# A change to a kernel

A Trainium2 kernel in raw Bass. Each change is traced through the code before it is run; then its result is given, and at the end why.

## The inputs

From the reference program:

~~~python
D_MODEL = 1024
BATCH = 1
SEQ = 256
DEPTH = 1
CHUNK = 64
EPS = 1e-6
GLA_HEADS = 4
GLA_DK = 128
GLA_DV = 128
GLA_LOWRANK = 16
GLA_TAU = 16.0
GLA_QK = GLA_HEADS * GLA_DK
GLA_V = GLA_HEADS * GLA_DV
SGU_GROUPS = 4
SGU_GROUP_DIM = 128
SGU_BLOCK = 128
SGU_W = SGU_GROUPS * SGU_GROUP_DIM
PEER_HEADS = 8
PEER_DKEY = 256
PEER_NKEYS = 128
PEER_TOPK = 16
PEER_EXPERTS = PEER_NKEYS * PEER_NKEYS
PEER_TOKEN_BLOCK = 128
IN_COLS = (GLA_QK, GLA_QK, GLA_V, GLA_V, GLA_LOWRANK, SGU_W, SGU_W, D_MODEL, D_MODEL)
IN_WIDTH = sum(IN_COLS)
ATTN_HEADS = 8
ATTN_QK_DIM = 32
ATTN_V_DIM = 2 * ATTN_QK_DIM
ATTN_WIDTH = ATTN_HEADS * ATTN_V_DIM
Q_BLOCK = 128
SSM_HEADS = 16
SSM_HEAD_DIM = 64
SSM_WIDTH = SSM_HEADS * SSM_HEAD_DIM
SSM_GROUPS = 2
SSM_HEADS_PER_GROUP = SSM_HEADS // SSM_GROUPS
SSM_STATE = 128
CONV_WIDTH = 4
CHUNK_2 = 128
MIX_WIDTH = ATTN_WIDTH + SSM_WIDTH
D_FF = 2816
Q_COLS = ATTN_HEADS * 2 * ATTN_QK_DIM
K_COLS = ATTN_HEADS * 2 * ATTN_QK_DIM
def setup_inputs(seed=0):
    out = dict(first_inputs(seed))
    for name, value in second_inputs(seed + 1).items():
        if name != "x":
            out[name + "_2"] = value
    return out
def setup_inputs(seed=0):
    import zlib
    import numpy as np
    out = dict(_drawn_inputs(seed))
    spreads = {}
    factors = {'gla_norm_g': 7.925,
     'sgu_ln_g': 11.824,
     'sgu_ln_b': 11.82,
     'sgu_b': 8.311,
     'lambda_q1_2': 8.0,
     'lambda_k1_2': 6.248,
     'lambda_k2_2': 45.925,
     'attn_subln_g_2': 3.068,
     'conv_b_2': 3.429,
     'ffn2_post_g_2': 3.571,
     'norm2_g': 2.829}
    for name, (base, spread) in spreads.items():
        noise = np.random.default_rng([zlib.crc32(name.encode()), seed]).standard_normal(out[name].shape)
        drawn = base * np.exp(spread * noise) if base else spread * noise
        out[name] = __import__('jax').numpy.asarray(drawn.astype(out[name].dtype))
    for name, factor in factors.items():
        out[name] = (out[name] * factor).astype(out[name].dtype)
    return out
~~~

## The kernel

This version passes the check below. Parts that the changes do not touch are left out, as marked.

~~~python
import math
from contextlib import ExitStack
import concourse.bass as bass
from concourse import mybir
P = 128
T, D = 256, 1024
NT, NK = T // P, D // P
RING = 3
PART = 1024
ITEM = 2 * PART
NBUF = 3
EPS = 1e-6
# ... lines 13 to 20 left out
NF = FF // P
AT_H, AT_D, AT_V = 8, 32, 64
LAMBDA_INIT = 0.8 - 0.6 * math.exp(0.0)
SSM_H, SSM_G, SSM_P = 16, 2, 64
# ... lines 25 to 63 left out
def _part(main=None, other=None):
    global _parts, _counted
    if main is None and other is None:
        _counted += 1
        PART_END[_parts] = ("part_used", _counted)
    else:
        PART_END[_parts] = other or ("main", main)
    _parts += 1
# ... lines 72 to 75 left out
def _by_feature(a, b, wa, wb):
    _part(), _part(main=a), _use((a, wa)), _part(), _part(main=b), _use((b, wb))
def _by_token(a, b, who):
    _part(), _part(), _part(), _part(main=b), _use((a, who), (b, who))
_use(("alr", "dve"))
_by_feature("q0", "q1", "dve", "dve")
_use(("z0", "dve"), ("z1", "dve"))
_by_token("k0", "k1", "dve")
_by_token("v0", "v1", "dve")
_use(("d0", "act"), ("d1", "act"), ("tot", "act"))
_by_token("r0", "r1", "act")
_by_token("su0", "su1", "act")
_use(*[(f"kv{n}", "dve") for n in range(4)])
_by_token("sv0", "sv1", "act")
_use(*[(n, "dve") for n in ("oe0", "oo0", "oe1", "oo1")])
_by_token("ga00", "ga01", "act")
_by_token("ga10", "ga11", "act")
_use(("mx0", "dve"), ("mx1", "dve"))
_by_token("gb00", "gb01", "act")
_by_token("gb10", "gb11", "act")
assert _parts == S_WA
def _wide(name, count, order=range(4)):
    for _ in range(count - 1):
        _part()
    _part(main=f"{name}3")
    _use(*[(f"{name}{i}", "dve") for i in order])
BY_HALF = (0, 2, 1, 3)
_wide("pa", 4)
_wide("pb", 4, BY_HALF)
_by_token("ho0", "ho1", "dve")
_by_token("ho2", "ho3", "dve")
assert _parts == S_WQ
for _h in range(8):
    _part(), _part(main=f"wq{_h}"), _use((f"wq{_h}", "act"))
    if _h:
        _use((f"sc{_h - 1}", "act"))
_use(("sc7", "act"))
assert _parts == S_EXP
for _n in range(EARLY):
    _part(other=("h_done", _n + 1))
for _n in range(EARLY):
    _part(other=("a_used", _n + 1))
assert _parts == S_LATE and BESIDE % FOUR == 0 and EARLY % UN == 0 and (P - 2 - EARLY) % UN == 0
_part(other=("h_done", EARLY + 1)), _part(other=("h_done", EARLY + 2))
for _n in range(EARLY, P - 2):
    _part(other=("h_done", _n + 3)), _part(other=("a_used", _n + 1))
_part(other=("a_used", P - 1)), _part(main="ex3")
_use(*[(f"ex{i}", "dve") for i in BY_HALF])
# ... lines 124 to 134 stand in the diff
FFA_COUNT = _counted
_feed_forward(0, "fa")
_use(("dt", "dve"))
for _j in range(3):
    _by_feature(f"xb{2 * _j}", f"xb{2 * _j + 1}", "dve", "dve")
_by_feature("aq0", "aq1", "dve", "dve")
_use(("cum", "act"), *[(f"ss{i}", "act") for i in range(4)], ("cb", "dve"))
_by_feature("ak0", "ak1", "dve", "dve")
_use(*[(f"ss{i}", "act") for i in range(4, 8)])
for _r in range(4):
    _use(*[(f"at{i}", "dve") for i in range(4 * _r, 4 * _r + 4)])
    _part(main="av1" if _r == 3 else None)
_use(("av0", "act"), ("av1", "act"))
_by_token("zz0", "zz1", "act")
_use(("yd0", "dve"), ("yd1", "dve"), ("st0", "act"), ("st1", "act"))
_by_token("zz2", "zz3", "act")
_use(("yo0", "dve"), ("yo1", "dve"), ("ao0", "dve"), ("ao1", "dve"), ("yd2", "dve"), ("yd3", "dve"))
assert _parts == S_WM
_wide("wm", 12)
assert _parts == S_FFB
FFB_COUNT = _counted
_feed_forward(NF, "fb")
assert _parts == S_END
MAIN_AT = {name: i for i, (name, _) in enumerate(MAIN)}
OWN_BANK = {"av0": 4, "av1": 5, "wm0": 4, "wm1": 5}
MAIN_BANK, _n = [], 0
for _name, _ in MAIN:
    MAIN_BANK.append(OWN_BANK.get(_name, _n % 4))
    _n += _name not in OWN_BANK
I_G, I_PRE = EXP0 + FIRST // 2, EXP0 + EARLY // 2
def ring_of(n, turn, two, three):
    if n < two:
        return n % turn
    if n < three:
        return (two + (n - two) % 2) % turn
    return (two + (n - three)) % turn
PART_BUF = [ring_of(p, NBUF, S_G, S_PRE) for p in range(S_END)]
ITEM_SLOT = [ring_of(i, RING, I_G, I_PRE) for i in range(ITEMS)]
SPARE_BUF, SPARE_SLOT = (S_G + 2) % NBUF, (I_G + 2) % RING
def before_in(ring, n):
    return next((m for m in range(n - 1, -1, -1) if ring[m] == ring[n]), None)
T_PART = {"n1": -3, "ya": S_WA - 9, "yb": S_WA, "mg": S_WO - 1, "n2": S_WQ - 1, "idx": S_G - 2,
          "ffa": S_FFA - 2, "mix": S_MIX - 2, "dtt": S_MIX + 1, "xs": S_AK - 1, "bm": S_AK - 1, "pt": S_WM - 1, "att": S_WM - 1,
          "ssm": S_WM + 2, "ffb": S_FFB - 2}
# ... lines 179 to 199 left out
def program(nc, x, panels1, experts, ffa, panels2, ffb, cols, conv_cols, w_low, w_gate_up, w_sgu, k12, w_dt,
# ... lines 201 to 209 left out
    with ctx:
# ... lines 211 to 215 left out
        whi = sb("whi", [P, NBUF, PART], f32r)
        wlo = sb("wlo", [P, NBUF, PART], f32r)
# ... lines 218 to 277 left out
        WB1 = cut(NBUF * PART // 2).bitcast(bf16).rearrange("p (b n) -> p b n", b=NBUF)
# ... lines 279 to 308 left out
        YOFF = cut(D)
# ... lines 310 to 313 left out
        WD = cut(NK, SSM_H)
# ... lines 315 to 319 left out
        AMAX, ASUM = cut(16, 2), cut(16, 2)
# ... lines 321 to 334 left out
        HID, HAf = sel[:, 0:2], sel[:, 2]
        RSB, RSB2 = YOFF[:, 0:T], prf[:, 0:T]
# ... lines 337 to 347 left out
        dve_step, act_step, dve_hidden = sem("dve_step"), sem("act_step"), sem("dve_hidden")
# ... lines 349 to 368 left out
        gu_done, silu_done, fa_ready, fa_used = sem("gu_done"), sem("silu_done"), sem("fa_ready"), sem("fa_used")
# ... lines 370 to 414 left out
        def half(item, h):
            return raw[:, ITEM_SLOT[item], PART * h:PART * h + PART]
# ... lines 417 to 421 left out
        def wait_part_used(eng, p):
# ... lines 423 to 425 left out
            else:
                eng.wait_ge({"part_used": part_used, "h_done": h_done, "a_used": a_used, "gu_done": gu_done,
                             "fa_used": fa_used}[kind], n)
# ... lines 429 to 544 left out
        def _(pe):
            def transposes(stage, srcs, norm=None, waits=None, pieces=None, scales=None):
                for j in range((len(srcs) + 3) // 4):
# ... lines 548 to 551 left out
                    for n, (q, s) in enumerate(four[0::2] + four[1::2]):
# ... lines 553 to 556 left out
                        if scales is None:
                            last = pe.transpose(t_bank(stage, j)[:, P * q:P * q + P], s, ident[:, :])
                        else:
                            last = pe.matmul(t_bank(stage, j)[:, P * q:P * q + P], s, scales[:, q % 2, :], start=True,
                                             stop=True)
                    last.then_inc(t_done, 1)
            def tile_transposes(stage, src, arrive, scales=None):
# ... lines 564 to 566 left out
                for tt in range(NT):
                    for j in range(pairs):
                        arrive(tt, j // 2)
                        for q in range(2):
                            c = slice(P * (2 * q + tt), P * (2 * q + tt) + P)
                            k = 2 * j + q
                            if scales is None:
                                last = pe.transpose(t_bank(stage, j)[:, c], src[:, tt, P * k:P * k + P], ident[:, :])
                            else:
                                last = pe.matmul(t_bank(stage, j)[:, c], src[:, tt, P * k:P * k + P], scales[:, tt, :],
# ... lines 577 to 630 left out
            def last_two(outs, parts, acts, used, arrive=None):
# ... lines 632 to 636 left out
                v_part(outs, parts[0], acts[0], False, False, (3,))[-1].then_inc(used, 1)
# ... lines 638 to 779 left out
            tile_transposes("n2", X, lambda tt, hf: pe.wait_ge(norm_out, tt + 1), scales=DG)
# ... lines 781 to 874 left out
                for s in range(UN):
                    output(i * UN + s, S_PRE + s, i * UN + (S_PRE + s + 1), s % 2)
            for b in range(2):
                pe.wait_ge(part_lo, S_LATE + b + 1)
                hidden_wide(S_LATE + b, b)
            with pe.Fori(0, (P - 2 - EARLY) // UN, 1) as i:
                for s in range(UN):
                    expert(i * UN + (EARLY + s), S_LATE + 2 + 2 * s, s % 2)
            output(P - 2, S_EXP + 2 * P - 2, S_EXP + 2 * P - 1, 0)
            output(P - 1, S_EXP + 2 * P - 1, S_EXP + 2 * P, 1, stop=True)
            def feed_forward(s0, base, outs):
                fb = base
                def scales():
                    pe.wait_ge(rs_ready, 4 if base else 2)
                    spread_scales(1, bank(outs[3]))
                def gate_up(f, p, lo, b, wait_bank=True, spread=False):
                    if spread and base:
                        scales()
                    pe.wait_ge(part_lo, lo)
                    if wait_bank:
                        pe.wait_ge(fa_ready, f + (fb - 1))
                    u_wide(ps[:, 6 - 2 * b], p).then_inc(part_used, 1)
                    if spread and not base:
                        scales()
                    pe.wait_ge(part_lo, lo + 1)
                    u_wide(ps[:, 7 - 2 * b], p + 1).then_inc(gu_done, 1)
                def down(f, p, lo, b, start=False, stop=False):
                    pe.wait_ge(part_lo, lo)
                    pe.wait_ge(fa_ready, f + (fb + 1))
                    last = v_part([bank(name) for name in outs], p, hidden_acts(b), start, stop)
                    if stop:
                        for ins in last:
                            ins.then_inc(main_done, 1)
                    else:
                        last[-1].then_inc(fa_used, 1)
                for name in outs:
                    claim(pe, name)
                gate_up(0, s0, s0 + 1, 0, wait_bank=base > 0)
                def chunk(f, s, start=False):
                    gate_up(f + 1, s0 + 2 + 3 * s, f * 3 + (s0 + 3), (s + 1) % 2, wait_bank=not start,
                            spread=start)
                    down(f, s0 + 4 + 3 * s, f * 3 + (s0 + 5), s % 2, start=start)
                for f in range(2):
                    chunk(f, f, start=(f == 0))
# ... lines 919 to 929 stand in the diff
                        pe.wait_ge(fa_first, 2 if base else 1)
                    else:
                        pe.wait_ge(fa_ready, NF + fb)
                pe.wait_ge(part_lo, s0 + 3 * NF - 1)
                pe.wait_ge(fa_ready, NF - 1 + fb)
                last_two([bank(name) for name in outs], (s0 + 3 * NF - 2, s0 + 3 * NF - 1), (hidden_acts(0), hidden_acts(1)),
                         fa_used, last_hidden)
            transposes("ffa", tiles(X, NK), pieces=lambda n: read_out(pe, f"ex{BY_HALF[n]}"))
            new_stream("ffa")
            feed_forward(S_FFA, 0, [f"fa{i}" for i in range(4)])
            tile_transposes("mix", X, lambda tt, hf: pe.wait_ge(x_piece, 2 * tt + hf + 1))
            new_stream("mix")
            pe.wait_ge(small_split, 2)
            claim(pe, "dt")
            for k in range(NK):
                chunk_in(k)
                c = slice(SSM_H * k, SSM_H * k + P)
                last = products(bank("dt")[:, 0:T], (HAh[:, 0, c], HAl[:, 0, c]),
                                (XTh[:, k], XTl[:, k], XTh[:, k]), False, k == 0, k == NK - 1)
            last.then_inc(main_done, 1)
            claim(pe, "xb0")
            claim(pe, "xb2")
            for c in range(2):
                pe.wait_ge(part_lo, S_XB + c + 1)
                u_part(bank("xb0")[:, T * c:T * c + T], S_XB + c).then_inc(main_done if c else part_used, 1)
                if c == 0:
                    pe.wait_ge(rs_ready, 3)
                    spread_scales(1, bank("xb2"))
            read_out(pe, "dt")
            t_claim(pe, "dtt", 0)
            for tt in range(NT):
                last = pe.transpose(t_bank("dtt", 0)[:, SSM_H * tt:SSM_H * tt + SSM_H],
                                    DTT[0:SSM_H, P * tt:P * tt + P], ident[0:SSM_H, 0:SSM_H])
            last.then_inc(t_done, 1)
            for j in range(1, 6):
                by_feature([f"xb{j}"], S_XB + 2 * j)
            by_feature(["aq0", "aq1"], S_AQ)
            transposes("xs", [XBC[:, k, P * tt:P * tt + P] for k in range(8) for tt in range(NT)],
                       waits=lambda j: (conv_silu, j + 1))
            pe.wait_ge(conv_silu, 5)
            transposes("bm", [XBC[:, 8 + g, 0:P] for g in range(2)])
            pe.wait_ge(ad_ready, 1)
            pe.wait_ge(pool_const2, 9)
            claim(pe, "cum")
# ... lines 974 to 1056 left out
        def _(act):
            steps = [0]
            parts = [0]
            def split_to(p):
                for q in range(parts[0], p + 1):
                    round_part(act, q)
                parts[0] = max(parts[0], p + 1)
# ... lines 1064 to 1077 left out
            def link(ins):
                steps[0] += 1
                ins.then_inc(act_step, 1)
                act.wait_ge(act_step, steps[0])
# ... lines 1082 to 1232 left out
            def gate_scale(g, b):
                act.wait_ge(hot_ready, g + 1)
                for j in range(BY_ACT):
                    last = act.activation(ONE2[:, b, j, :], ONE2[:, b, j, :], ACT.Copy,
                                          scale=gT[:, bass.ds(g * ONES + j, 1)])
                last.then_inc(one_scaled, 1)
# ... lines 1239 to 1245 left out
            gate_scale(0, 0)
            split_to(S_G + 1)
            for g in range(1, FOUR):
# ... lines 1249 to 1251 left out
                gate_scale(g, g % 2)
            with act.Fori(1, BESIDE // FOUR, 1) as i:
                for s in range(FOUR):
# ... lines 1255 to 1260 left out
                    gate_scale(g, s % 2)
# ... lines 1262 to 1265 left out
            def expert_gelu(n, b):
                act.wait_ge(h_sum, n + (1 - EARLY))
                act.activation(HID[:, b, :], HID[:, b, :], ACT.Gelu_apprx_tanh).then_inc(gelu_done, 1)
# ... lines 1269 to 1294 left out
            warm_root(1)
            split_to(S_FFA + 1)
            stream_hi("ffa")
            split_to(S_FFA + 2)
            norm_squares(2, tiles, [lambda: read_out(act, "ex1"), lambda: read_out(act, "ex3")])
            norm_squares(3, [XN2[:, tt, :] for tt in range(NT)], [lambda: act.wait_ge(yf_ready, 1), lambda: act.wait_ge(yf_ready, 2)])
            norm_roots(2)
            split_to(S_FFA + 3)
            norm_roots(3)
            def mixing_loads():
                act.dma_start(PG, row_post[1:2, :].broadcast_to([P, D])).then_inc(post_in, 16)
                act.dma_start(WD, w_dt).then_inc(mix_in, 16)
                act.dma_start(CONV, conv_cols).then_inc(mix_in, 16)
                act.dma_start(SMALL, row_small.rearrange("(o a) n -> o a n", o=1).broadcast_to([P, 3, SSM_H]))\
                   .then_inc(mix_in, 16)
                act.dma_start(LAM, row_lam.rearrange("(o a) n -> o a n", o=1).broadcast_to([P, 4, AT_D]))\
                   .then_inc(mix_in, 16)
            def feed_forward(s0, base):
                def silu(f, b):
                    act.wait_ge(gate_sum, f + (base + 1))
                    act.activation(HID[:, b, :], HID[:, b, :], ACT.Silu).then_inc(silu_done, 1)
                used = NF - 1 if base else 0
                counted = FFB_COUNT if base else FFA_COUNT
                split_to(s0 + 4)
                silu(0, 0)
                split_to(s0 + 7)
                silu(1, 1)
                if base:
                    act.dma_start(PG, row_post[3:4, :].broadcast_to([P, D])).then_inc(post_in, 16)
                else:
                    mixing_loads()
                with act.Fori(1, NF // 2 - 2, 1) as i:
                    for s in range(2):
                        f, p = i * 2 + s, s0 + 2 + 3 * s
                        for j in range(3):
                            q = p + j
                            wait_loaded(act, item_of(q), i * 16)
                            if j == 0:
                                act.wait_ge(part_used, f + (counted + 1))
                            elif j == 1:
                                act.wait_ge(gu_done, f + (base + 1))
                            else:
                                act.wait_ge(fa_used, f + used)
                            act.activation(whi[:, buf(q), :], half(item_of(q), q % 2), ACT.Copy)\
# ... lines 1339 to 1352 stand in the diff
            products_of = lambda name: ([bank(f"{name}{i}") for i in range(4)],
                                        [lambda i=i: arrived(act, f"{name}{i}") for i in range(4)])
            warm_root(2)
            tile_stats(4, *products_of("fa"))
            split_to(S_MIX + 1)
            stream_hi("mix")
            norm_stats(5, tiles, [lambda: act.wait_ge(x_half, 2), lambda: act.wait_ge(x_new, 4)])
            act.dma_start(PG, row_post[2:3, :].broadcast_to([P, D])).then_inc(post_in, 16)
            def conv_first(j):
                split_to(S_XB + 2 * j + 4)
                read_out(act, f"xb{j}")
                for c in range(2 * j, 2 * j + 2):
                    last = act.activation(XBC[:, c, :], XRAW[:, c, CONVW - 1:], ACT.Identity,
                                          scale=CONV[:, c, CONVW - 1:CONVW], bias=CONV[:, c, CONVW:CONVW + 1])
                last.then_inc(conv_begun, 1)
            def conv_act(j):
                act.wait_ge(conv_out, j + 1)
                act.activation(XBC[:, 2 * j:2 * j + 2, :], XBC[:, 2 * j:2 * j + 2, :], ACT.Silu).then_inc(conv_silu, 1)
            def to_tokens(j):
                turned_pair("xs", j)
                b = t_bank("xs", j).rearrange("p (k t n) -> p t k n", k=2, t=NT)
                dst = XS[:, :, T * j:T * j + T].rearrange("p t (k n) -> p t k n", k=2)
                act.activation(dst, b, ACT.Copy).then_inc(t_read[(T_AT["xs"] + j) % 2], 1)
            conv_first(0)
            act.wait_ge(dt_abs, 1)
            link(act.activation(DU, DU, ACT.Exp, scale=-1.0))
            act.activation(SMALL[:, 1, :], SMALL[:, 1, :], ACT.Exp)
            act.wait_ge(lam_sum, 1)
            act.activation(LS[:, 2:4], LS[:, 0:2], ACT.Exp).then_inc(lam_exp, 1)
            act.activation(DU, DU, ACT.Ln, bias=1.0).then_inc(dt_ln, 1)
            conv_first(1)
            for j in range(2, 6):
                conv_first(j)
                conv_act(j - 2)
            conv_act(4)
            split_to(S_AQ + 3)
            conv_act(5)
            for j in range(4):
                to_tokens(j)
            turned_pair("bm", 0)
            act.activation(BM, t_bank("bm", 0)[:, 0:2 * P].rearrange("p (g n) -> p g n", g=2), ACT.Copy)\
               .then_inc(t_read[T_AT["bm"] % 2], 1)
            b = take("cum")
            read_done(act.activation(ECUM, b[:, 0:3 * SSM_H].rearrange("p (a h) -> p a h", a=3), ACT.Exp))
# ... lines 1397 to 1463 left out
        def _(dve):
            steps = [0]
            parts = [0]
            def split_to(p):
                for q in range(parts[0], p + 1):
                    if not pooled(q):
                        rest_part(dve, q)
                parts[0] = max(parts[0], p + 1)
# ... lines 1472 to 1485 left out
            def link(ins):
                steps[0] += 1
                ins.then_inc(dve_step, 1)
                dve.wait_ge(dve_step, steps[0])
# ... lines 1490 to 1565 left out
            def small_parts(src, n):
                w = src.rearrange("p k c -> p (k c)").unsqueeze(1).broadcast_to([P, n, P])
                hi, lo = (part[:, 0, 0:P * n].rearrange("p (a c) -> p a c", a=n) for part in (HAh, HAl))
                link(dve.tensor_copy(hi, w))
                dve.tensor_tensor(lo, w, hi.bitcast(f32), ALU.subtract).then_inc(small_split, 1)
# ... lines 1571 to 1573 left out
            small_parts(WL, 2)
# ... lines 1575 to 1785 left out
            def one_hots(g, b, first=False):
                hots(ONE2[:, b, 0:BY_ACT, :], i2T, g, BY_ACT).then_inc(hot_ready, 1)
                hots(ONE1[b], i1T, g, ONES)
                if not first:
# ... lines 1790 to 1797 left out
            for g in range(FOUR):
# ... lines 1799 to 1801 left out
                one_hots(g, g % 2, first=g == 0)
# ... lines 1803 to 1826 left out
            def early_hidden(n, b, wait_used=True, tile=slice(0, T)):
                if wait_used:
                    dve.wait_ge(a_used, n - 1)
                dve.tensor_copy(HAh[:, b, tile], G[:, n, tile]).then_inc(dve_hidden, 1)
                dve.wait_ge(dve_hidden, n + 1)
# ... lines 1832 to 1844 left out
            def hidden_sum(n, b):
                dve.wait_ge(h_done, n + 1)
                dve.tensor_reduce(HID[:, b, :], ps[:, 4 + b].rearrange("p (a t) -> p t a", a=2), AX, ALU.add)\
                   .then_inc(h_sum, 1)
            def expert_gate(n, b):
                dve.wait_ge(gelu_done, n + 1)
                dve.wait_ge(a_ready, n)
                dve.tensor_tensor(HAf, HID[:, b, :], G[:, n, :], ALU.mult).then_inc(dve_hidden, 1)
                dve.wait_ge(dve_hidden, n * 2 + (1 - EARLY))
                dve.wait_ge(a_used, n - 1)
                dve.tensor_copy(HAh[:, b, :], HAf).then_inc(dve_hidden, 1)
                dve.wait_ge(dve_hidden, n * 2 + (2 - EARLY))
                dve.tensor_tensor(HAl[:, b, :], HAf, HAh[:, b, :].bitcast(f32), ALU.subtract).then_inc(a_ready, 1)
# ... lines 1858 to 1863 left out
                split_to(S_EXP + 3 + 2 * n)
            with dve.Fori(1, (P - 2 - EARLY) // UN, 1) as i:
                for s in range(UN):
                    n, p = i * UN + (EARLY + s), S_LATE + 2 + 2 * s
                    for j in range(2):
                        dve.wait_ge(part_hi, n * 2 + (S_EXP + 3 + j))
                        dve.tensor_tensor(wlo[:, buf(p + j), :], half(item_of(p), j),
                                          whi[:, buf(p + j), :].bitcast(f32), ALU.subtract).then_inc(part_lo, 1)
                        if j == 0:
                            hidden_sum(n + 1, (s + 1) % 2)
                            expert_gate(n, s % 2)
            parts[0] = S_EXP + 2 * P - 2
            split_to(S_EXP + 2 * P - 2)
            hidden_sum(P - 1, 1)
            expert_gate(P - 2, 0)
            split_to(S_EXP + 2 * P - 1)
            expert_gate(P - 1, 1)
            split_to(S_FFA)
            for i in BY_HALF:
                tt, hf = i // 2, i % 2
                b = arrived(dve, f"ex{i}")
                xp = X[:, tt, 512 * hf:512 * hf + 512]
                read_done(dve.tensor_tensor(xp, xp, b, ALU.add))
            read_out(dve, "ex3")
            dve.sem_inc(x_new, 1)
            split_to(S_FFA + 1)
            stream_lo("ffa")
            split_to(S_FFA + 2)
            dve.wait_ge(final_in, 16)
            for tt in range(NT):
                dve.tensor_tensor(XN2[:, tt, :], X[:, tt, :], FG, ALU.mult).then_inc(yf_ready, 1)
            def first_scales():
                norm_root(2)
                mean, first, second = nst[:, 1, 4:6], nst[:, 0, 8:10], nst[:, 1, 8:10]
                link(dve.tensor_tensor(mean, first, first, ALU.mult))
                dve.wait_ge(norm_sq, sum(NORM_PARTS[:4]))
                dve.tensor_tensor(mean, mean, nst[:, 1, 0:2], ALU.mult).then_inc(norm_ms, 1)
                norm_root(3)
                dve.tensor_tensor(second, second, first, ALU.mult).then_inc(rs_ready, 1)
            def feed_forward(s0, base):
                used = NF - 1 if base else 0
                def hidden_step(f, n):
                    dve.wait_ge(dve_hidden, f * 5 + (2 * P + 5 * base - EARLY + n))
                def gate_reduce(f, b):
# ... lines 1908 to 1915 stand in the diff
                    gate_scale(f, b)
                def up_reduce(f, b, wait_used=True):
                    if wait_used or f or base:
# ... lines 1919 to 1955 stand in the diff
                       .then_inc(fa_ready, 1)
                split_to(s0 + 2)
                if base:
                    norm_root(7)
                    dve.sem_inc(rs_ready, 1)
                    split_to(s0 + 3)
                gate_reduce(0, 0)
                up_reduce(0, 0, wait_used=False)
                if not base:
                    first_scales()
                    split_to(s0 + 3)
                dve.wait_ge(rs_spread, 4 if base else 2)
                spread = bank("fb3" if base else "fa3")[:, 0:T]
                gate_scale(0, 0, spread)
                link(dve.tensor_copy(RSB, spread))
                up_scale(0, 0, wait_used=False)
                split_to(s0 + 4)
                if not base:
                    for tt, done in enumerate((x_half, x_new)):
                        dve.tensor_scalar(X[:, tt, :], XN2[:, tt, :], nst[:, 0, 8 + tt:9 + tt], None, ALU.mult)\
                           .then_inc(done, 1)
                split_to(s0 + 5)
                gate_add(1, 1)
                split_to(s0 + 7)
                times_up(1, 1, wait_used=False)
                with dve.Fori(1, NF // 2 - 2, 1) as i:
                    for s in range(2):
                        f, p = i * 2 + s, s0 + 2 + 3 * s
                        for j in range(3):
                            q = p + j
                            dve.wait_ge(part_hi, f * 3 + (s0 + 3 + j))
                            dve.tensor_tensor(wlo[:, buf(q), :], half(item_of(q), q % 2),
                                              whi[:, buf(q), :].bitcast(f32), ALU.subtract).then_inc(part_lo, 1)
                            if j == 0:
                                gate_add(f, s)
                        times_up(f, s)
# ... lines 1992 to 2019 stand in the diff
            split_to(S_XB + 2)
            dve.wait_ge(rs_spread, 3)
            link(dve.tensor_copy(RSB2, bank("xb2")[:, 0:T]))
            dve.wait_ge(mix_in, 16 * 4)
            b = take("dt")
            read_done(dve.tensor_tensor(DTT[0:SSM_H, :], b[0:SSM_H, 0:T], RSB2[0:SSM_H, :], ALU.mult))
            turned_pair("dtt", 0)
            link(dve.tensor_tensor(DT, t_bank("dtt", 0)[:, 0:2 * SSM_H].rearrange("p (t h) -> p t h", t=NT),
                                   SMALL[:, 0, :].unsqueeze(1).broadcast_to([P, NT, SSM_H]), ALU.add))
            dve.sem_inc(t_read[T_AT["dtt"] % 2], 1)
            dve.scalar_tensor_tensor(DU, DT, -1.0, DT, ALU.mult, ALU.max).then_inc(dt_abs, 1)
            link(dve.tensor_scalar(DT, DT, 0.0, None, ALU.max))
            lam = LAM.rearrange("p (a b) n -> p a b n", a=2)
            link(dve.tensor_tensor(lam[:, :, 0, :], lam[:, :, 0, :], lam[:, :, 1, :], ALU.mult))
            dve.tensor_reduce(LS[:, 0:2], lam[:, :, 0, :], AX, ALU.add).then_inc(lam_sum, 1)
            two = RSB2.unsqueeze(1).broadcast_to([P, 2, T])
            def conv_rows(j):
                b = take(f"xb{j}")
                read_done(dve.tensor_tensor(XRAW[:, 2 * j:2 * j + 2, CONVW - 1:], b.rearrange("p (c t) -> p c t", c=2),
                                            two, ALU.mult))
                split_to(S_XB + 2 * j + 4)
            def conv(j):
                read_out(dve, f"xb{j}")
                dve.wait_ge(conv_begun, j + 1)
                for w in range(CONVW - 1):
                    for c in range(2 * j, 2 * j + 2):
                        ins = dve.scalar_tensor_tensor(XBC[:, c, :], XRAW[:, c, w:w + T], CONV[:, c, w:w + 1],
                                                       XBC[:, c, :], ALU.mult, ALU.add)
                    if w < CONVW - 2:
                        link(ins)
                ins.then_inc(conv_out, 1)
            dve.wait_ge(pool_const2, 9)
            conv_rows(0)
            conv(0)
            split_to(S_XB + 5)
            conv_rows(1)
            conv(1)
            split_to(S_XB + 7)
            dve.wait_ge(dt_ln, 1)
            link(dve.tensor_tensor(DT, DT, DU, ALU.add))
            ins = dve.scalar_tensor_tensor(AD, DT, -1.0, SMALL[:, 1, :].unsqueeze(1).broadcast_to([P, NT, SSM_H]),
                                           ALU.mult, ALU.mult)
            ins.then_inc(ad_ready, 1)
            dve.wait_ge(lam_exp, 1)
# ... lines 2064 to 2118 left out
            def normalise(r):
# ... lines 2120 to 2122 left out
                second = ASUM[:, four, :].rearrange("p (h b) t -> p h b t", b=2)[:, :, 1, :]
                link(dve.tensor_scalar(second, second, LS[:, 5:6], None, ALU.mult))
# ... lines 2125 to 2183 left out
            after("yd3")
            link(dve.tensor_tensor(XS[:, 1, :], XS[:, 1, :], YOFF, ALU.add))
            split_to(S_WM + 3)
            dve.tensor_tensor(XS[:, 1, :], XS[:, 1, :], Z[:, 1, :], ALU.mult).then_inc(ssm_gated, 1)
            dve.wait_ge(ssm_sq, 2)
            rs = head_scale(3, 4, 512)
            for g in range(2):
                for tt in range(NT):
                    y = XS[:, tt, 512 * g:512 * g + 512]
                    dve.tensor_scalar(y, y, rs[:, 2 * tt + g:2 * tt + g + 1], None, ALU.mult).then_inc(ssm_y, 1)
            split_to(S_WM + 4)
            stream_lo("ssm")
            split_to(S_FFB)
            post_norm(6, [f"wm{i}" for i in range(4)], 2)
            stream_lo("ffb")
            feed_forward(S_FFB, NF)
            post_norm(8, [f"fb{i}" for i in range(4)], 3)
def kernel(**inputs):
    import numpy as np
    import concourse.bacc as bacc
    from concourse.bass_utils import run_bass_kernel_spmd as run
    a = {k: np.asarray(v) for k, v in inputs.items()}
    def items(parts):
        return parts.reshape(-1, 2, P, PART).transpose(0, 2, 1, 3).reshape(-1, P, ITEM)
    def tok(w):
        return items(w.reshape(4, 2, P, 512).transpose(0, 2, 1, 3).reshape(4, P, PART))
    def feat(w):
        return items(w.reshape(NK, P, 4, P).transpose(2, 1, 0, 3).reshape(4, P, PART))
    def wide(w):
        return items(w.reshape(4, P, D))
    def features(v, n):
        return v.reshape(n, P).T
    w_in = a["w_in"][0]
    at1 = {"q": 0, "k": 512, "v": 1024, "r": 1536, "su": 2064, "sv": 2576, "ga0": 3088, "ga1": 3600, "gb0": 4112,
           "gb1": 4624}
    p1 = [(feat if n == "q" else tok)(w_in[:, c:c + 512]) for n, c in at1.items()]
    p1 += [wide(a["w_branch_a"][0]), wide(a["w_branch_b"][0])]
    p1 += [tok(a["w_out"][0][:, 512 * j:512 * j + 512]) for j in range(2)]
    p1 += [feat(a["peer_wq"][0][:, 512 * j:512 * j + 512]) for j in range(4)]
    u = a["peer_u"][0].reshape(P, P, NK, P).transpose(1, 3, 2, 0).reshape(P, P, PART)
    v = a["peer_v"][0].reshape(P, P, D).transpose(1, 0, 2)
    between = np.stack([u[EARLY + 2:], v[EARLY:-2]], axis=1).reshape(-1, P, PART)
    experts = items(np.concatenate([u[:EARLY], v[:EARLY], u[EARLY:EARLY + 2], between, v[-2:]]))
    def ffn(n):
# ... lines 2228 to 2235 stand in the diff
    p2 += [wide(a["w_out_2"][0][512 * j:512 * j + 512]) for j in range(3)]
    cols = np.concatenate([
        features(a["norm1_g"][0], 8), features(a["norm2_g"][0], 8), features(a["gla_norm_g"][0], 4),
        features(a["ffn1_pre_g_2"][0], 8), features(a["mix_pre_g_2"][0], 8), features(a["ffn2_pre_g_2"][0], 8),
        np.tile(a["attn_subln_g_2"][0], 2)[:, None], features(a["ssm_norm_g_2"][0], 8),
        a["sgu_b"][0].T, features(a["final_g"], 8)], axis=1)
    conv_cols = np.concatenate([a["conv_w_2"][0].reshape(CONVW, XC, P).transpose(2, 1, 0),
                                a["conv_b_2"][0].reshape(XC, P).T[:, :, None]], axis=2)
    arrays = {
        "x": a["x"], "panels1": np.concatenate(p1), "experts": experts, "ffa": ffn(1), "panels2": np.concatenate(p2),
        "ffb": ffn(2), "cols": cols, "conv_cols": conv_cols,
        "w_low": w_in[:, 2048:2064].reshape(NK, P, LOWR).transpose(1, 0, 2),
        "w_gate_up": np.concatenate([a["w_gate_up"][0], a["b_gate"]]),
        "w_sgu": a["sgu_w"][0].transpose(2, 0, 1),
        "k12": np.stack([a["peer_k1"][0].T, a["peer_k2"][0].T], axis=1),
        "w_dt": w2[:, 4096:4112].reshape(NK, P, SSM_H).transpose(1, 0, 2),
        "row_ln": np.concatenate([a["sgu_ln_g"], a["sgu_ln_b"]]),
        "row_post": np.stack([a["final_g"], a["ffn1_post_g_2"][0], a["mix_post_g_2"][0], a["ffn2_post_g_2"][0]]),
        "row_small": np.concatenate([a["dt_bias_2"], a["a_log_2"], a["d_skip_2"]]),
        "row_lam": np.concatenate([a[f"lambda_{n}_2"] for n in ("q1", "k1", "q2", "k2")]),
    }
    arrays = {f"in_{n}": np.ascontiguousarray(v) for n, v in arrays.items()}
    nc = bacc.Bacc("TRN2", target_bir_lowering=False, num_devices=1)
    args = [nc.dram_tensor(n, v.shape, mybir.dt.from_np(v.dtype), kind="ExternalInput").ap()
            for n, v in arrays.items()]
    out = nc.dram_tensor("out", (1, T, D), mybir.dt.float32, kind="ExternalOutput").ap()
    program(nc, *args, out)
    r = run(nc, [arrays], core_ids=[0])
    return r.results[0]["out"]
~~~

## The check

Each version is built for the chip and then run in the instruction-level simulator with its race detector on. The run must end, and the outputs must be finite and agree with the reference within bounds. A version can fail by a data race, a semaphore race, a deadlock, NaN or inf, wrong values, a read of memory that it has not written, or a refusal by the build. The simulator fills memory that was never written with NaN and refuses most reads of bytes that still belong to an earlier tile.

## Change 1, to the kernel above

~~~diff
--- before.py
+++ after.py
@@ -124,11 +124,12 @@
 def _feed_forward(base, last):
     _part(), _part(other=("gu_done", base + 1))
     used = (NF - 1) * (base > 0)
-    for f in range(NF - 3):
+    for f in range(NF - 4):
         _part(), _part(other=("gu_done", base + f + 2)), _part(other=("fa_used", used + f + 1))
-    for f in (NF - 2, NF - 1):
+    for f in range(NF - 3, NF):
         _part(), _part(other=("gu_done", base + f + 1))
-    _part(other=("fa_used", used + NF - 2)), _part(other=("fa_used", used + NF - 1))
+    for f in range(NF - 4, NF - 1):
+        _part(other=("fa_used", used + f + 1))
     _part(main=last + "3")
     _use(*[(f"{last}{i}", "dve") for i in range(4)])
 assert _parts == S_FFA
@@ -919,11 +920,12 @@
                 with pe.Fori(1, (NF - 4) // 2, 1) as i:
                     for s in range(2):
                         chunk(i * 2 + s, s)
-                chunk(NF - 4, 0)
-                for b in range(2):
-                    p = s0 + 3 * NF - 7 + 2 * b
-                    gate_up(NF - 2 + b, p, p + 1, b)
-                down(NF - 3, s0 + 3 * NF - 3, s0 + 3 * NF - 2, 1)
+                for f in range(NF - 3, NF):
+                    p = s0 + 3 * NF - 10 + 2 * (f - NF + 3)
+                    gate_up(f, p, p + 1, f % 2)
+                for f in range(NF - 4, NF - 2):
+                    p = s0 + 3 * NF - 4 + f - NF + 4
+                    down(f, p, p + 1, f % 2)
                 def last_hidden(tt):
                     if tt == 0:
                         pe.wait_ge(part_lo, s0 + 3 * NF)
@@ -1339,14 +1341,15 @@
                                .then_inc(part_hi, 1)
                         silu(f, s)
                 parts[0] = s0 + 3 * NF - 10
-                split_to(s0 + 3 * NF - 8)
+                split_to(s0 + 3 * NF - 9)
                 silu(NF - 4, 0)
-                split_to(s0 + 3 * NF - 6)
+                split_to(s0 + 3 * NF - 7)
                 silu(NF - 3, 1)
-                split_to(s0 + 3 * NF - 3)
+                split_to(s0 + 3 * NF - 4)
                 silu(NF - 2, 0)
+                split_to(s0 + 3 * NF - 2)
+                silu(NF - 1, 1)
                 split_to(s0 + 3 * NF - 1)
-                silu(NF - 1, 1)
                 if not base:
                     split_to(S_MIX)
             feed_forward(S_FFA, 0)
@@ -1908,8 +1911,8 @@
                     dve.wait_ge(gu_done, f + (base + 1))
                     dve.tensor_reduce(HID[:, b, :], ps[:, 6 - 2 * b].rearrange("p (a t) -> p t a", a=2), AX, ALU.add)\
                        .then_inc(dve_hidden, 1)
-                def gate_scale(f, b, scales=RSB):
-                    hidden_step(f, 1)
+                def gate_scale(f, b, scales=RSB, reduced=1):
+                    hidden_step(f, reduced)
                     dve.tensor_tensor(HID[:, b, :], HID[:, b, :], scales, ALU.mult).then_inc(gate_sum, 1)
                 def gate_add(f, b):
                     gate_reduce(f, b)
@@ -1919,37 +1922,36 @@
                         dve.wait_ge(fa_ready, f + base)
                     dve.tensor_reduce(HAf, ps[:, 7 - 2 * b].rearrange("p (a t) -> p t a", a=2), AX, ALU.add)\
                        .then_inc(dve_hidden, 1)
-                def up_scale(f, b, wait_used=True):
+                def up_product(f, b):
                     hidden_step(f, 2)
                     dve.tensor_tensor(HAf, HAf, RSB, ALU.mult).then_inc(dve_hidden, 1)
                     hidden_step(f, 3)
                     dve.wait_ge(silu_done, f + (base + 1))
                     dve.tensor_tensor(HAf, HID[:, b, :], HAf, ALU.mult).then_inc(dve_hidden, 1)
+                def up_parts(f, b, wait_used=True, copied=5):
                     hidden_step(f, 4)
                     if wait_used:
                         dve.wait_ge(fa_used, f + (used - 1))
                     dve.tensor_copy(HAh[:, b, :], HAf).then_inc(dve_hidden, 1)
-                    hidden_step(f, 5)
+                    hidden_step(f, copied)
                     dve.tensor_tensor(HAl[:, b, :], HAf, HAh[:, b, :].bitcast(f32), ALU.subtract)\
                        .then_inc(fa_ready, 1)
+                def up_scale(f, b, wait_used=True):
+                    up_product(f, b)
+                    up_parts(f, b, wait_used)
                 def times_up(f, b, wait_used=True):
                     up_reduce(f, b, wait_used)
                     up_scale(f, b, wait_used)
                 def last_times_up(f, b):
                     up_reduce(f, b)
+                    up_product(f, b)
                     split_to(s0 + 3 * NF - 1)
-                    hidden_step(f, 2)
-                    dve.tensor_tensor(HAf, HAf, RSB, ALU.mult).then_inc(dve_hidden, 1)
-                    hidden_step(f, 3)
-                    dve.wait_ge(silu_done, f + (base + 1))
+                    hidden_step(f, 4)
                     dve.wait_ge(fa_used, f + (used - 1))
                     first, second = slice(0, P), slice(P, T)
-                    link(dve.tensor_tensor(HAf[:, first], HID[:, b, first], HAf[:, first], ALU.mult))
                     link(dve.tensor_copy(HAh[:, b, first], HAf[:, first]))
                     dve.tensor_tensor(HAl[:, b, first], HAf[:, first], HAh[:, b, first].bitcast(f32), ALU.subtract)\
                        .then_inc(fa_first, 1)
-                    dve.tensor_tensor(HAf[:, second], HID[:, b, second], HAf[:, second], ALU.mult).then_inc(dve_hidden, 1)
-                    hidden_step(f, 4)
                     dve.tensor_copy(HAh[:, b, second], HAf[:, second]).then_inc(dve_hidden, 1)
                     hidden_step(f, 5)
                     dve.tensor_tensor(HAl[:, b, second], HAf[:, second], HAh[:, b, second].bitcast(f32), ALU.subtract)\
@@ -1992,28 +1994,32 @@
                 parts[0] = s0 + 3 * NF - 10
                 split_to(s0 + 3 * NF - 10)
                 gate_add(NF - 4, 0)
+                split_to(s0 + 3 * NF - 9)
+                times_up(NF - 4, 0)
                 split_to(s0 + 3 * NF - 8)
-                times_up(NF - 4, 0)
+                gate_add(NF - 3, 1)
                 split_to(s0 + 3 * NF - 7)
-                gate_add(NF - 3, 1)
+                times_up(NF - 3, 1)
                 split_to(s0 + 3 * NF - 6)
-                times_up(NF - 3, 1)
-                split_to(s0 + 3 * NF - 4)
                 gate_add(NF - 2, 0)
+                split_to(s0 + 3 * NF - 5)
+                up_reduce(NF - 2, 0)
+                up_product(NF - 2, 0)
                 split_to(s0 + 3 * NF - 3)
-                times_up(NF - 2, 0)
+                gate_reduce(NF - 1, 1)
+                gate_scale(NF - 1, 1, RSB, reduced=0)
                 split_to(s0 + 3 * NF - 2)
-                gate_add(NF - 1, 1)
+                up_parts(NF - 2, 0, copied=6)
                 last_times_up(NF - 1, 1)
                 if not base:
                     split_to(S_MIX)
             feed_forward(S_FFA, 0)
             dve.wait_ge(mix_in, 16 * 4)
-            dve.wait_ge(fa_used, NF - 1)
-            small_parts(WD, 2)
             dve.wait_ge(x_half, 1)
             dve.wait_ge(x_new, 3)
             post_norm(4, [f"fa{i}" for i in range(4)], 1)
+            dve.wait_ge(fa_used, NF - 1)
+            small_parts(WD, 2)
             stream_lo("mix")
             norm_root(5)
             dve.sem_inc(rs_ready, 1)
@@ -2228,8 +2234,8 @@
         gu = np.stack([a[f"ffn{n}_w_{w}_2"][0].reshape(NK, P, NF, P).transpose(2, 1, 0, 3).reshape(NF, P, PART)
                        for w in ("gate", "up")], axis=1)
         down = a[f"ffn{n}_w_down_2"][0].reshape(NF, 1, P, D)
-        steps = np.concatenate([gu[1:-2], down[:-3]], axis=1).reshape(-1, P, PART)
-        return items(np.concatenate([gu[0], steps, gu[-2], gu[-1], down[-3:, 0]]))
+        steps = np.concatenate([gu[1:-3], down[:-4]], axis=1).reshape(-1, P, PART)
+        return items(np.concatenate([gu[0], steps, gu[-3:].reshape(-1, P, PART), down[-4:, 0]]))
     w2 = a["w_in_2"][0]
     at2 = {"aq": 0, "ak": 512, "av": 1024, "xbc0": 2560, "xbc1": 3072, "xbc2": 3584, "z0": 1536, "z1": 2048}
     p2 = [(feat if n[0] in "xa" and n != "av" else tok)(w2[:, at2[n]:at2[n] + 512]) for n in PANELS2[:8]]
~~~

### Trace

1. The diff, in order.
 - `_feed_forward` table: chunks `NF-3` to `NF-4`, three trailing gate/up pairs, then downs closed by `fa_used`.
 - PE tail: gate/up for `NF-3..NF-1`, then downs `NF-4`, `NF-3`, then `last_two`. Touches banks 4 to 7, `gu_done`, `part_used`, `fa_used`.
 - ACT tail: new `split_to` limits around four `silu` calls.
 - DVE helpers: `gate_scale` gets `reduced`; `up_scale` splits into `up_product` and `up_parts`; `last_times_up` multiplies whole HAf.
 - DVE tail: hidden `NF-2` is held in HAf across the gate of `NF-1`.
 - `small_parts(WD, 2)` moves behind `post_norm(4)`.
 - Host packing of `steps`, `gu[-3:]`, `down[-4:]`.

2. Part table, NF = 2816/128 = 22. First pair: offsets 0, 1. Chunks f = 0..17 hold gate f+1, up f+1, down f: offsets 2..55. Pairs 19, 20, 21 take 56..61. Downs 18..21 take 62..65. The total is 66, as before (2+57+4+3). Gates counted by `part_used`: 1+18+3 = 22, against 1+19+2 = 22, so FFB_COUNT keeps its value. Packing: `gu[0]` 2, `gu[1:-3]` with `down[:-4]` 18×3 = 54, then 6 and 4. `down[-4:, 0]` is (4, P, 1024). Data order and table agree.

3. PE. The Fori runs i = 1..8, f = 2..17, so chunk 17 issues gate 18. Then f = 19: p = s0+3·22-10 = s0+56, b = 1; f = 20: s0+58, b = 0; f = 21: s0+60, b = 1. Downs: f = 18 at s0+62, f = 19 at s0+63; `last_two` uses s0+64 and s0+65. Matches step 2. `fa_used` for downs 0..19 is 20, and `last_two` adds the 21st, equal to `used = NF - 1` for the second block.

4. Can PE overwrite PSUM that DVE still reads? `gate_up` waits `fa_ready, f + (fb - 1)`. Gate 20 writes banks 6 and 7 after count 19, which hidden 18 gives after both its reduces. Gate 21 writes 4 and 5 after count 20, hidden 19. Hidden 20's reduces read 6 and 7, untouched by then; downs write the `fa` banks. `gate_reduce(21)` waits gu_done 22. Closed by the `fa_ready` waits in `gate_up`.

5. Does delaying down 18 until after up 21 make a circle? The consecutive ring at this end reuses a buffer after three parts.
 - ACT 56, 57 need gate 18, up 18. `silu(18)` needs `gate_add(18)`, which DVE does after part 56. DVE `times_up(18)` waits fa_used 17, down 16.
 - ACT 58 needs down 17, whose hidden 17 was made in the loop. ACT 59 needs gate 19 (lo of 56, hidden 17). `silu(19)`: DVE reaches `gate_add(19)` after 58, and up 19 has lo of 57.
 - DVE `times_up(19)` needs fa_used 18, down 17, which precedes gate 19 on PE.
 - ACT 60, 61, 62 need up 19, gate 20, up 20. Gate 20 needs hidden 18; up 20 needs lo of 59. Neither needs `silu(20)`, which follows them.
 - DVE: lo 60, `gate_add(20)`, lo 61, `up_reduce(20)` (fa_ready 20), `up_product(20)` after `silu(20)`.
 - ACT 63, 64 need gate 21 and up 21: lo 60, lo 61, hidden 19, all earlier. `silu(21)` needs gate_sum 22.
 - DVE: lo 62, 63, then `gate_reduce(21)` and its scale, then lo 64.
 - `up_parts(20)` waits fa_used 19, down 18, which has hidden 18 and lo 62. Hidden 20 then allows `up_reduce(21)` at fa_ready 21.
 - Part 65 needs down 18. The final copy waits fa_used 20, down 19, with lo 63 and hidden 19 present.
 Every wait points backwards; no circle.

6. Do the `dve_hidden` counts survive the interleave? Drop the constant base. Before hidden 20 the count is 100. Gate reduce 101, up reduce 102, products 103, 104. `gate_reduce(21)` makes 105, and `hidden_step(21, 0)` = 105 is met by exactly that increment. `up_parts(20)`: `hidden_step(20, 4)` = 104 is already passed; the copy makes 106 and `copied=6` waits 106. `up_reduce(21)` gives 107, step 2 = 107; 108, step 3; 109, step 4 = 109; the second-half copy 110, step 5 = 110. Five per hidden still, so the next block's `5 * base` holds. All increments come from DVE, whose queue the Trainium skill (PSUM page) calls strict FIFO, so the thresholds cannot be met out of turn.

7. Is HAf overwritten while held? Between `up_product(20)` and `up_parts(20)` DVE writes `wlo` and `HID[:, 1]`. HAf is `sel[:, 2]`, HID is `sel[:, 0:2]`: disjoint. `up_reduce(21)` rewrites HAf only after fa_ready 21, the completion of hidden 20's subtraction. `HID[:, 1]` was last read by hidden 19's product, finished by its step 4.

8. The Trainium skill's VectorE page warns that a same-engine read after write is stale without a wait. In `last_times_up`, the full product is followed by `hidden_step(f, 4)` before the copies; the first copy is in `link`, whose `dve_step` wait precedes the subtraction; the second copy has step 5. `fa_first` follows the first HAl write, `fa_ready` the second. Covered. HAh slot 1 is protected by fa_used 20, and slot 0 by 19.

9. `small_parts(WD, 2)` writes `part[:, 0, 0:256]` of HAh and HAl, slot 0 only. `fa_used, NF - 1` moves with it: down 20 has read slot 0 by then, and down 21 reads slot 1. `mix_in` remains in front. PE waits `small_split, 2` only after transposes fed by `x_piece`; does `post_norm(4)` need that PE step? Nothing printed makes it so; its body is left out. No printed line touches HAh between.

10. First trips: `gate_scale(0, 0, spread)` keeps `reduced=1`; `up_scale(0, 0, wait_used=False)` passes that flag to `up_parts`. ACT and DVE Foris still end at f = 17, offset 55, matching `parts[0] = s0 + 3 * NF - 10`. The loader and `pooled` are left out; the DVE Fori splits the feed-forward parts of its own trips itself and item counts are unchanged.

11. The riskiest access is hidden 20 held in HAf while the counter runs on; `copied=6` and `reduced=0` give the exact counts, and `up_reduce`'s fa_ready wait guards the buffer. No fault was found in the counts, buffers, banks or packing. The remaining doubt lies in the omitted lines of `post_norm` and the loaders. The forecast is that the version passes.

Verdict before the run: it passes the check (chance of passing: 88 in 100).

### Result

The version passed the check. It also gave the right result on a Trainium2 chip.

## Why change 1 passed

A near version deadlocked:

~~~text
DeadlockException: Deadlock detected!
simulate(): machine quiescent with 8 timeline(s) still parked — deadlock:
  Core 0: DVE waits for an instruction of its own.
  The program has branches, so an instruction said to be still to come may never run.
  Core 0: DVE is stuck at I-9137 (TensorTensor, kernel.py:1916): dve_hidden (Sem123) is 295 and must be >= 296. DVE I-9142 (TensorCopy, kernel.py:1935) would add 1, but comes 3 instructions after this wait, on the same engine; 44 more instructions would add to it.
[cut]
~~~

From that version to this one:

~~~diff
--- before.py
+++ after.py
@@ -1912,6 +1912,6 @@
                     dve.tensor_reduce(HID[:, b, :], ps[:, 6 - 2 * b].rearrange("p (a t) -> p t a", a=2), AX, ALU.add)\
                        .then_inc(dve_hidden, 1)
-                def gate_scale(f, b, scales=RSB):
-                    hidden_step(f, 1)
+                def gate_scale(f, b, scales=RSB, reduced=1):
+                    hidden_step(f, reduced)
                     dve.tensor_tensor(HID[:, b, :], HID[:, b, :], scales, ALU.mult).then_inc(gate_sum, 1)
                 def gate_add(f, b):
@@ -1929,10 +1929,10 @@
                     dve.wait_ge(silu_done, f + (base + 1))
                     dve.tensor_tensor(HAf, HID[:, b, :], HAf, ALU.mult).then_inc(dve_hidden, 1)
-                def up_parts(f, b, wait_used=True):
+                def up_parts(f, b, wait_used=True, copied=5):
                     hidden_step(f, 4)
                     if wait_used:
                         dve.wait_ge(fa_used, f + (used - 1))
                     dve.tensor_copy(HAh[:, b, :], HAf).then_inc(dve_hidden, 1)
-                    hidden_step(f, 5)
+                    hidden_step(f, copied)
                     dve.tensor_tensor(HAl[:, b, :], HAf, HAh[:, b, :].bitcast(f32), ALU.subtract)\
                        .then_inc(fa_ready, 1)
@@ -2007,7 +2007,8 @@
                 up_product(NF - 2, 0)
                 split_to(s0 + 3 * NF - 3)
-                gate_add(NF - 1, 1)
+                gate_reduce(NF - 1, 1)
+                gate_scale(NF - 1, 1, RSB, reduced=0)
                 split_to(s0 + 3 * NF - 2)
-                up_parts(NF - 2, 0)
+                up_parts(NF - 2, 0, copied=6)
                 last_times_up(NF - 1, 1)
                 if not base:
~~~

The fragile place is the single counter `dve_hidden`, whose thresholds `f * 5 + ... + n` assume that one hidden block's five increments end before the next block's begin. Change 1 breaks that order: `gate_reduce(NF - 1, 1)` now runs before the copy in `up_parts(NF - 2, 0, ...)`. Leaving out the constant, hidden 20 has reached 104, and the reduce of 21 makes 105. `reduced=0` asks for 105.

The near version called `gate_add(NF - 1, 1)`, whose `hidden_step(f, 1)` asks for 106. The message shows this: `dve_hidden` is 295 and must be >= 296, and the next increment, TensorCopy I-9142, stands 3 instructions later on the same engine. That is likely the HAh copy in `up_parts`. DVE waits on its own later work, as the message says; the code's count agrees.

`copied=6` mends the second count. The copy makes 106, while the default asks for 105, already reached, so the subtraction would not wait for the copy it reads. The near version stopped before that place, so this fault was not run. The Trainium skill's VectorE page says such a same-engine read can be stale without a semaphore.

In the kernel before the change, `times_up(NF - 2, 0)` finished before `gate_add(NF - 1, 1)`, so the plain thresholds held.

The trace in hindsight. The forecast was right. Step 6 decided it: counts 105, 106, 107 to 110, with `reduced=0` and `copied=6` matching them, and the near version's 295 against 296 is the same sum one short. The recount agrees on 66 parts, 22 counted gates, downs at offsets 62 to 65, and the bank and `fa_used` thresholds. Step 9 rested on the left-out body of `post_norm`, and step 10 on the left-out loader and `pooled`; the passing run settles both doubts for this version, and the chip's right result agrees with it.

To carry over. To carry over, when a change interleaves two blocks that share one counting semaphore on an engine, recount each wait against the increments in the new order: one that asks for an increment that only the engine's own later instructions make parks the engine, one too low can let a read go ahead of its write where nothing else orders the two.
